# A change to a kernel

A Trainium2 kernel in raw Bass. Each change is traced through the code before it is run; then its result is given, and at the end why.

## The inputs

From the reference program:

~~~python
D_MODEL = 2048
BATCH = 1
SEQ = 512
DEPTH = 1
DEC_BATCH = 8
DEC_SEQ = 4
PAST_LEN = 4096
PAGE_SIZE = 128
N_META = 16
H_A = 4
DH_A = 128
D_A = H_A * DH_A
H_IDX = 16
D_IDX = 64
TOPK_MAX = 256
N_BUCKETS = 32
MAX_DIST = 128
Q_BLOCK = 128
H_B = 12
P_B = 64
D_B = H_B * P_B
N_B = 128
G_B = 2
CONV_W = 4
CONV_B = D_B + 2 * G_B * N_B
H_C = 6
DK_C = 128
DV_C = 128
D_C = H_C * DV_C
CONV_C = 2 * H_C * DK_C + H_C * DV_C
D_MIX = D_A + D_B + D_C
D_FF = 4 * D_MODEL
CHUNK = 64
EPS = 1e-6
ATTN_SCALE = DH_A ** -0.5
IDX_SCALE = (H_IDX * D_IDX) ** -0.5
SPLIT_SIZES = (D_A, D_A, D_A, H_IDX * D_IDX, D_IDX, H_IDX, D_B, CONV_B, H_B, CONV_C, D_C, H_C, H_C)
N_IN = sum(SPLIT_SIZES)
kernel_name = "hybrid_dsa_ssd_gdn_decode_step"
~~~

The reference program's inputs, by name, type and shape:

~~~text
x_prompt: float32 [1, 512, 2048]
x_sample: float32 [8, 4, 2048]
cache_k: float32 [1, 320, 128, 4, 128]
cache_v: float32 [1, 320, 128, 4, 128]
cache_kidx: float32 [1, 320, 128, 64]
page_table: int32 [8, 32]
state_ssm_conv: float32 [1, 8, 3, 1280]
state_ssm: float32 [1, 8, 12, 64, 128]
state_gdn_conv: float32 [1, 8, 3, 2304]
state_gdn: float32 [1, 8, 6, 128, 128]
meta_tokens: float32 [16, 2048]
rel_bias: float32 [32, 4]
norm_mix: float32 [1, 2048]
w_in: float32 [1, 2048, 7784]
q_norm: float32 [1, 128]
k_norm: float32 [1, 128]
ssm_conv_w: float32 [1, 4, 1280]
ssm_conv_b: float32 [1, 1280]
ssm_dt_bias: float32 [1, 12]
ssm_A_log: float32 [1, 12]
ssm_D: float32 [1, 12]
ssm_norm: float32 [1, 768]
gdn_conv_w: float32 [1, 4, 2304]
gdn_dt_bias: float32 [1, 6]
gdn_A_log: float32 [1, 6]
gdn_norm: float32 [1, 128]
w_out: float32 [1, 2048, 2048]
norm_mlp: float32 [1, 2048]
w_up: float32 [1, 2048, 8192]
w_down: float32 [1, 8192, 2048]
~~~

## The kernel

This version passes the check below. Parts that the changes do not touch are left out, as marked.

~~~python
from collections import namedtuple
from contextlib import ExitStack
import numpy as np
import concourse.bass as bass
from concourse import mybir
F32 = mybir.dt.float32
U32 = mybir.dt.uint32
I32 = mybir.dt.int32
ALU = mybir.AluOpType
ACT = mybir.ActivationFunctionType
AX = mybir.AxisListType
AP = bass.AP
P = 128
D = 2048
KT = D // P
SEQ, META = 512, 16
TP = SEQ + META
DB, DT = 8, 4
TS = DB * DT
TOK = TP + TS
HALF = TOK // 2
NT = [128, 128, 128, 128, TOK - 512]
TAIL = NT[4]
TAILP = TP - 512
HA, DH = 4, 128
DA = HA * DH
HI, DI = 16, 64
# ... lines 28 to 123 left out
class LoadAndNorm:
    def __init__(self, nc, dram, sb):
        self.nc, self.dram, self.sb = nc, dram, sb
    def enter(self, ctx, stage, ps):
        sem = lambda n: ctx.enter_context(self.nc.semaphore(f"ln_{n}"))
        sbuf = lambda n, s: ctx.enter_context(self.nc.sbuf_tensor(f"ln_{n}", s, F32))
# ... lines 130 to 138 left out
    def x_tok(self, i):
        if i < 3:
            return self.first3[:, i, :]
        flat = (self.stage if i == 3 else self.tile)[:, :, :].rearrange("p a b -> p (a b)")
# ... lines 143 to 180 left out
        h, sb = self.sb["h"], self.sb
# ... lines 182 to 198 left out
    def turn_out(self, dve):
        for i in range(5):
            for g in range(4):
                n = 4 * i + g
                dve.wait_ge(self.turned, n + 1)
                src = self.turn_ps[n % 4][:, :].rearrange("p (k t) -> p k t", k=4)[:, :, 0:NT[i]]
# ... lines 205 to 238 left out
class ConvAhead:
    def __init__(self, nc, dram, sb, first_load):
        self.nc, self.dram, self.sb, self.at = nc, dram, sb, first_load + DIRECT[0]
    def enter(self, ctx, stored, staged):
        sem = lambda n: ctx.enter_context(self.nc.semaphore(f"ca_{n}"))
        sbuf = lambda n, s: ctx.enter_context(self.nc.sbuf_tensor(f"ca_{n}", s, F32))
# ... lines 245 to 320 left out
    def finish(self, act, job):
# ... lines 322 to 328 left out
        src = AP(tensor=own.tensor, offset=own.offset, ap=[list(own.ap[0]), [7, DB], [1, DT]])
# ... lines 330 to 340 left out
        self.raw_in, self.hi_ready, self.split = (
            [ctx.enter_context(nc.semaphore(f"{tag}_{n}{q}")) for q in range(PARTS)] for n in ("raw_in", "hi_ready", "split"))
# ... lines 343 to 346 left out
def fetch_half(sp, dram, sb, ld, q, done):
    at, half = 0, ld.kn // PARTS
    for col, width in ld.segs:
        k0 = ld.k0 + half * q
        src = dram["w_in"][0, P * k0:P * (k0 + half), col:col + width]
# ... lines 352 to 354 left out
def project_in(nc, dram, sb, plan, tag, banks, side=None, front=None, ahead=None, weights=None, fetched=0, after=None):
    h, ring, raw = sb["h"], sb["w_ring"], sb["w_raw"]
    loads = loads_of(plan)
    N = len(loads)
    with ExitStack() as ctx:
        sem = lambda n: ctx.enter_context(nc.semaphore(f"{tag}_{n}"))
        stage = after.stage if after else ctx.enter_context(nc.sbuf_tensor(f"{tag}_stage", [P, 4, CH], F32))
        ps = [ctx.enter_context(nc.psum_tensor(f"{tag}_ps{n}", [P, CH], F32)) for n in range(banks)]
        weights = weights or Weights(ctx, nc, tag)
        raw_in, hi_ready, split = weights.raw_in, weights.hi_ready, weights.split
# ... lines 365 to 407 left out
        def low(eng, n):
            slot_free(eng, n)
            for q in range(PARTS):
                eng.wait_ge(raw_in[q], arrived(n))
                eng.wait_ge(hi_ready[q], n + 1)
                eng.tensor_tensor(f32r(ring[:, n % 2, 1, half_of(q, n)]), raw[:, q, whole(q, n)],
                                  ring[:, n % 2, 0, half_of(q, n)], ALU.subtract).then_inc(split[q], 1)
# ... lines 415 to 497 left out
        def _(act):
            def high(n):
                slot_free(act, n)
                for q in range(PARTS):
                    act.wait_ge(raw_in[q], arrived(n))
                    act.activation(f32r(ring[:, n % 2, 0, half_of(q, n)]), raw[:, q, whole(q, n)], ACT.Copy
                                   ).then_inc(hi_ready[q], 1)
# ... lines 505 to 600 left out
        self.eng, self.sem, self.n = eng, sem, 0
# ... lines 602 to 611 left out
def convolve(nc, dram, consts, sb):
    with ExitStack() as ctx:
        sem = lambda n: ctx.enter_context(nc.semaphore(n))
        sbuf = lambda n, s: ctx.enter_context(nc.sbuf_tensor(n, s, F32))
# ... lines 616 to 624 left out
        small = [ctx.enter_context(nc.psum_tensor(f"conv_small{n}", [P, P], F32)) for n in range(2)]
# ... lines 626 to 635 left out
        before = lambda at: sum(f in nth for f in strips[0:at])
# ... lines 637 to 645 left out
        raw, bias, alog = sbuf("g_raw", [P, 5, 24]), sbuf("g_bias", [P, 18]), sbuf("g_alog", [P, 18])
# ... lines 647 to 652 left out
        ps = ctx.enter_context(nc.psum_tensor("g_ps", [P, 5, 36], F32))
        pe_ps = ctx.enter_context(nc.psum_tensor("g_el", [P, 13, 18], F32))
        g_par_in, cleared, raw_in, g_chain, exp_u, ln_w, exp_b, rate_ready, g_ready, sums, cums, done = (
            sem(f"g_{n}") for n in ("par_in", "cleared", "raw_in", "chain", "exp_u", "ln_w", "exp_b", "rate_ready",
                                    "g_ready", "sums", "cums", "done"))
        za, wr, sq_ready, summed, root, wend_out = (sem(f"g_{n}") for n in ("za", "wr", "sq_ready", "summed", "root", "wend_out"))
# ... lines 659 to 721 left out
        def _(act):
            def silu(f):
# ... lines 724 to 729 left out
                src = AP(tensor=own.tensor, offset=own.offset, ap=[list(own.ap[0]), [7, DB], [1, DT]])
# ... lines 731 to 906 left out
def scans(nc, dram, consts, sb):
    with ExitStack() as ctx:
        sem = lambda n: ctx.enter_context(nc.semaphore(f"sc_{n}"))
        sbuf = lambda n, s: ctx.enter_context(nc.sbuf_tensor(f"sc_{n}", s, F32))
# ... lines 911 to 913 left out
        flat = lambda ps: ps[:, :, :].rearrange("p a b -> p (a b)")
# ... lines 915 to 1307 left out
        part = slice(384 * k, 384 * (k + 1))
# ... lines 1309 to 1314 left out
def scans_tail(nc, dram, sb):
    with ExitStack() as ctx:
        sem = lambda n: ctx.enter_context(nc.semaphore(f"tl_{n}"))
        sbuf = lambda n, s: ctx.enter_context(nc.sbuf_tensor(f"tl_{n}", s, F32))
# ... lines 1319 to 1322 left out
        flat = lambda ps: ps[:, :, :].rearrange("p a b -> p (a b)")
# ... lines 1324 to 1382 left out
        def _(pool):
# ... lines 1384 to 1420 left out
            for z in range(2):
                part = slice(PB * z, PB * (z + 1))
                src = sb["el"][part, 5:13, 0:12].rearrange("p b (q r) -> p q b r", r=2)[:, :, :, z]
# ... lines 1424 to 1711 left out
def gate_and_norm(nc, dram, sb):
    with ExitStack() as ctx:
        sem = lambda n: ctx.enter_context(nc.semaphore(f"gn_{n}"))
        mix, ss, yb, yc = sb["mix"], sb["gate_ss"], sb["y_ssd"], sb["y_gdn"]
        n, z, z_tail, sq = TAIL, sb["z"], sb["tm"][0:TAIL, 0, :], sb["sT"][0:TAIL, :]
        st_smp = sb["tm"][:, 2:4, :].rearrange("p i c -> p (i c)")[:, 0:DB * DBm].rearrange("p (b h e) -> p b h e", b=DB, h=HC)
        ps = [ctx.enter_context(nc.psum_tensor(f"gn_ps{n}", [P, 4, P], F32)) for n in range(8)]
# ... lines 1719 to 1783 left out
        def _(pe):
            for i in range(5):
# ... lines 1786 to 1788 left out
                for g in range(3):
# ... lines 1790 to 1792 left out
                    for x in range(4):
                        f = 4 * g + x
                        src = (yb if f < 6 else yc)[0:m, i, P * (f % 6):P * (f % 6 + 1)]
                        last = pe.transpose(ps[c % 8][:, x, 0:m], src, sb["ident"][0:m, 0:m])
                    last.then_inc(s["turned"], 1)
KB = 12
UNITS = D // P
# ... lines 1800 to 1805 stand in the diff
    due = [next(stream, None) for stream in streams]
    while any(at is not None for at in due):
        who = min((at, n) for n, at in enumerate(due) if at is not None)[1]
# ... lines 1809 to 1815 left out
def highs_at(n):
    return 9.0 if n == 1 else unit_at(n - 1) + 1.0
def logits_at(i, h):
# ... lines 1819 to 1824 stand in the diff
        sbuf = lambda n, s: ctx.enter_context(nc.sbuf_tensor(f"ao_{n}", s, F32))
        psum = lambda n: ctx.enter_context(nc.psum_tensor(f"ao_{n}", [P, CH], F32))
        att, qz = sbuf("att", [P, 9, TOK]), sbuf("qz", [P, 8, 2, TP])
        qT, kT, kiT = att[:, 0:HA, :], att[:, HA:2 * HA, :], att[:, 2 * HA, :]
        v_tok, wi, toe, causal = sbuf("v_tok", [P, 5, DA]), sbuf("wi", [P, 5, HI]), sbuf("toe", [P, HA, 640]), sbuf("causal", [P, P])
        qi4, wq, sel, selw = sbuf("qi4", [P, P]), sbuf("wq", [P, 2]), sbuf("sel", [P, META]), sbuf("selw", [P, 2, META])
# ... lines 1831 to 1838 stand in the diff
        ring, raw = (sb["ao_ring0"], sbuf("ring1", [P, 2, UW])), sb["ao_raw"]
        s_ps, t_ps, o_bank = [psum("s0"), psum("s1")], psum("t"), psum("o")
        o_ps = o_bank[:, :].rearrange("p (h d) -> p h d", h=HA)
        w_ps = [psum(f"w{n}") for n in range(4)]
        names = ("par_in", "wi_in", "wq_in", "ki_in", "chain", "copied", "w_scaled",
                 "qi4_ready", "blank",
                 "relu_out", "acc", "mask_ready", "bm_ready", "lg_ready", "lg_out", "exp_ready", "p_ready", "p_turned",
                 "pT_out", "pv", "o_out", "score", "sums_out",
# ... lines 1847 to 1852 stand in the diff
        f32r = lambda ap: ap.bitcast(F32R)
        rows, keys = [P, P, P, P, TAILP], [P * (i + 1) for i in range(4)] + [TP]
        blocks = lambda i: [(P * b, min(P, keys[i] - P * b)) for b in range(i + 1)]
        relus = lambda i, h: HI * (i - 1) + h
        half_of = lambda q: slice(UW // PARTS * q, UW // PARTS * (q + 1))
        WIDE = TP // 2
        wide = ((0, slice(0, WIDE)), (1, slice(WIDE, TP)))
# ... lines 1860 to 1871 left out
        def freed(eng, use):
# ... lines 1873 to 1875 left out
            if kind == "i":
                eng.wait_ge(s["relu_out"], relus(i, h) + 1)
            elif kind == "w":
                eng.wait_ge(s["relu_out"], relus(4, 0) + 2 * h + 2)
            elif kind == "s":
                eng.wait_ge(s["sums_out"], 1)
            else:
                eng.wait_ge(s["lg_out"], HA * i + h + 1)
# ... lines 1884 to 1886 left out
        def slot_free(eng, n):
            if n >= 2:
                eng.wait_ge(s["product"], 2 * (n - 1))
        block = ctx.enter_context(nc.Block())
        @block.sync
        def _(sp):
            new = dram["projN"]
            flat = lambda name: (dram[name].rearrange("a b t h d -> (a b t) (h d)") if len(dram[name].shape) == 5
# ... lines 1895 to 1897 left out
            def weights():
                for n in range(1, UNITS):
                    yield unit_at(n - 2) + 4 if n > 2 else 5.0 * (n - 1)
                    for q in range(PARTS):
                        sp.wait_ge(split[q], n)
                        sp.dma_start(raw[:, q, :].rearrange("p (k w) -> p k w", k=KB // PARTS),
                                     w_rows[q][:, :, P * n:P * (n + 1)]).then_inc(raw_in[q], 16)
# ... lines 1905 to 1923 left out
            def skewed(cols, done):
                skew = dram["skew"]
                for h in range(HA):
                    src = AP(tensor=skew.tensor, offset=skew[h].offset + 127 + cols.start, ap=[[767, P], [1, cols.stop - cols.start]])
                    sp.dma_start(toe[:, h, cols], src).then_inc(done, 16)
            def value_rows(i, done):
                tok = slice(P * i, P * i + NT[i])
                sp.dma_start(v_tok[0:NT[i], i, :], new[tok, N_V:N_V + DA]).then_inc(done, 16)
# ... lines 1932 to 1938 left out
            def late_inputs():
                queries(1)
                heads_of_att(slice(P, TOK), qk_in[1])
# ... lines 1942 to 1945 left out
            def tail_weights():
                yield 17.0
                for hh in range(8):
                    sp.dma_start(wq[META * hh:META * (hh + 1), :], new[512:TP, N_WI + 2 * hh:N_WI + 2 * hh + 2]
                                 ).then_inc(s["wq_in"], 16)
            def inputs():
                yield 80.0
# ... lines 1953 to 1958 stand in the diff
                        yield unit_at(n - 3) + 5
                        sp.wait_ge(s["added"], 2 * (n - 3))
                        sp.dma_start(x_t[:, n - 4, META:], xin[:, n % 4, :]).then_inc(x_out[n % 4], 16)
                    if n < UNITS:
                        yield (4.0, 4.1, 6.0, 6.1)[n] if n < 4 else unit_at(n - 3) + 8
                        if n >= 4:
                            sp.wait_ge(x_out[n % 4], 16 * (n // 4))
                        if n == 0:
# ... lines 1967 to 1976 stand in the diff
        def _(pe):
            def weights():
                for n in range(UNITS):
                    for k in range(KB):
# ... lines 1981 to 1987 left out
                        for a, b in ((0, 0), (0, 1), (1, 0)):
                            w = f32r(ring[n % 2][:, a, P * k:P * (k + 1)])
                            for half in range(2):
                                first, last = k == 0 and a == b == 0, k == KB - 1 and a == 1
                                if first and n >= 2:
                                    pe.wait_ge(s["added"], 2 * (n - 2) + half + 1)
# ... lines 1994 to 2163 left out
                        dve.tensor_tensor(dst, dst, w_ps[2 * (n % 2) + half][:, 0:HM], ALU.add).then_inc(s["added"], 1)
# ... lines 2165 to 2219 left out
                dve.tensor_copy(outT[:, :, P * i:P * i + rows[i]], o_ps[:, :, 0:rows[i]]).then_inc(s["o_out"], 1)
# ... lines 2221 to 2305 left out
class SampleKeys:
    GR, AHEAD, NG = 8, 4, PAST // 1024
    def __init__(self, nc, ctx, early, dram, consts, sb):
        self.nc, self.dram, self.consts, self.sb = nc, dram, consts, sb
        sem = lambda n: ctx.enter_context(nc.semaphore(f"sk_{n}"))
        sbuf = lambda n, s, t=F32: early.enter_context(nc.sbuf_tensor(f"sk_{n}", s, t, side="right"))
        part = lambda at, n: sb["early"][:, 512 * at:512 * (at + n)]
        self.raw = [part(n, 1) for n in range(self.AHEAD)]
# ... lines 2314 to 2318 left out
        self.stage = early.enter_context(nc.sbuf_tensor("pi_stage", [P, 4, CH], F32, side="right"))
# ... lines 2320 to 2329 left out
        s, sb, dram = self.s, self.sb, self.dram
# ... lines 2331 to 2343 left out
    def queries(self, sp, staged):
        for n in range(4):
            sp.wait_ge(self.stored[n], 16 * ((staged - n + 3) // 4))
        src = self.dram["projT"][0:(HI - 2) * DI, TP:TOK].rearrange("(h d) t -> d h t", d=DI)
# ... lines 2348 to 2355 left out
        s, sb = self.s, self.sb
# ... lines 2357 to 2429 left out
def sample_scores(nc, dram, consts, sb, keys, weights, loads):
    with ExitStack() as ctx:
        sem = lambda n: ctx.enter_context(nc.semaphore(f"ss_{n}"))
        sbuf = lambda n, s, t=F32: ctx.enter_context(nc.sbuf_tensor(f"ss_{n}", s, t))
# ... lines 2434 to 2442 left out
        raw, sign, q = keys.raw, keys.sign, keys.q_parts
# ... lines 2444 to 2458 left out
        def _(pool):
            def low(n, part):
                pool.wait_ge(weights.hi_ready[part], n + 1)
                pool.tensor_tensor(f32r(ring[:, n, 1, half_of_load(part, loads[n])]), w_raw[:, part, whole_of_load(loads[n])],
                                   ring[:, n, 0, half_of_load(part, loads[n])], ALU.subtract).then_inc(weights.split[part], 1)
# ... lines 2464 to 2590 left out
        self.nc, self.dram, self.sb = nc, dram, sb
# ... lines 2592 to 2599 left out
        s, sb, gains, ss, ps = self.s, self.sb, self.gains, self.ss, self.ps
        chosen, step = Chain(dve, self.chosen), Chain(dve, s["chain"])
        sc, best, idx, qkv = sb["ssc"], sb["best"], sb["idx"], sb["s_qkv"]
# ... lines 2603 to 2615 left out
                dve.tensor_reduce(ss, self.sq, AX.X, ALU.add).then_inc(s["summed"], 1)
# ... lines 2617 to 2629 left out
        s, sb, dram = self.s, self.sb, self.dram
# ... lines 2631 to 2706 left out
class AttendSample:
    dve_lows = DVE_LOWS
    def __init__(self, nc, dram, consts, sb):
        self.nc, self.dram, self.consts, self.sb = nc, dram, consts, sb
    def enter(self, ctx):
        nc = self.nc
        sbuf = lambda n, s, t=F32: ctx.enter_context(nc.sbuf_tensor(f"as_{n}", s, t))
# ... lines 2714 to 2733 left out
        small, pos_bank, dead_bank, self.o_ps = psum("small"), psum("pos_bank"), psum("dead_bank"), psum("o_bank")
# ... lines 2735 to 2781 left out
    def sync(self, sp, n):
# ... lines 2783 to 2791 left out
        if 0 <= i < 5:
            flat = lambda name: self.dram[name].rearrange("a b t h d -> (a b t) (h d)")
# ... lines 2794 to 2827 left out
        s, N, sb = self.s, self.N, self.sb
# ... lines 2829 to 2840 left out
        step(dve.tensor_copy(pos[:, 0:TOPS], sb["idx"][first, :]))
# ... lines 2842 to 2916 left out
                dve.tensor_reduce(self.ss[0:NT[i], :], self.sq[0:NT[i], :, :], AX.X, ALU.add).then_inc(s["summed"], 1)
# ... lines 2918 to 2990 left out
    def tensor(self, pe, place):
        s, sb, N, eye = self.s, self.sb, self.N, self.sb["ident"]
# ... lines 2993 to 3026 left out
        if place % 2 == 1 and 0 <= i < 5:
# ... lines 3028 to 3032 left out
            for x in range(2):
                for h in range(HA):
                    pe.transpose(self.turned_ps[x][:, P * h:P * h + n], self.qk[i % 3][0:n, DA * x + DH * h:DA * x + DH * (h + 1)],
# ... lines 3036 to 3048 left out
        if place == AT_OUT:
            pe.wait_ge(s["o_ready"], 1)
# ... lines 3051 to 3058 stand in the diff
GROUPS = UPS // GJ
IPS = D // (4 * P)
# ... lines 3061 to 3068 left out
def raw_slots():
    at = {"11": 2, "12": 0, "21": 1, "22": 3, "sum": 4, "spare": 5}
    out = []
    for _ in range(QUADS):
        out.append(at)
        at = {"11": at["spare"], "12": at["11"], "21": at["sum"], "22": at["21"], "sum": at["12"], "spare": at["22"]}
    return out
def output_and_mlp(nc, dram, sb):
    with ExitStack() as ctx:
# ... lines 3078 to 3099 stand in the diff
        rows = x[:, 4:16, :].rearrange("p k (a t) -> p (k a) t", a=2)
# ... lines 3101 to 3109 stand in the diff
                landed[q, name] = 16 * uses[slots[q][name]]
        def mix_row(a, r):
            return hc[:, r, a, 7, :] if r < 7 else hc[:, 6, a, 6, :]
# ... lines 3113 to 3118 left out
        def slot_free(eng, n):
            if n >= SLOTS:
                if n - SLOTS < OUT_PIECES:
                    eng.wait_ge(tile_done, 2 * (n - SLOTS + 1))
                else:
# ... lines 3124 to 3135 stand in the diff
                eng.wait_ge(s_done, 4 * q + {"S1": 1, "S3": 2, "S2": 3, "S4": 4}[NAMES[idx]])
            else:
                eng.wait_ge(raw_in[slots[q][NAMES[idx]]], landed[q, NAMES[idx]])
# ... lines 3139 to 3153 stand in the diff
                    src = up[kh][:, :, 2 * P * q + P * mh:2 * P * q + P * (mh + 1)]
                else:
# ... lines 3156 to 3162 stand in the diff
                elif q == 1:
                    sp.wait_ge(prepared, 8)
                else:
                    sp.wait_ge(lo, 6)
                load(q, "11")
                sp.wait_ge(lo, piece(q - 1, 2) + 1 if q else 7)
# ... lines 3169 to 3172 left out
                sp.wait_ge(lo, piece(q - 1, 3) + 1 if q else 8)
                load(q, "21")
                if q:
                    sp.wait_ge(lo, piece(q - 1, 4) + 1)
# ... lines 3177 to 3186 left out
            def load_hidden(g, c):
                slot, half = home(g, c)
                if g < 2:
                    sp.wait_ge(product, 7 * (UPS - 1) + MOVES.index(slot) + 1)
                else:
# ... lines 3192 to 3207 stand in the diff
                    sp.dma_start(x_t[:, 4 * part:4 * part + 4, META:], x[:, 4 * part:4 * part + 4, :]).then_inc(x_saved[part], 16)
            for q in range(QUADS):
                loads(q)
                if q == 0:
                    sp.wait_ge(added, 16)
                    sp.dma_start(x_t[:, 12:16, META:], x[:, 12:16, :]).then_inc(x_saved[3], 16)
                if 2 <= q < UPS + 2:
                    store_hidden(q - 2)
                if q == UPS + 1:
                    sp.wait_ge(x_saved[1], 16)
                    sp.dma_start(x[:, 4:8, :], x_t[:, 4:8, META:]).then_inc(x_back[1], 16)
                if q == UPS + 2:
                    for part in (2, 3):
                        sp.wait_ge(x_saved[part], 16)
                        sp.wait_ge(hid_out, 32 * UPS)
                        sp.dma_start(x[:, 4 * part:4 * part + 4, :], x_t[:, 4 * part:4 * part + 4, META:]
# ... lines 3224 to 3229 left out
        def _(pe):
            def add_squares(t):
                pe.wait_ge(sq_ready, t + 1)
# ... lines 3233 to 3235 left out
                last.then_inc(summed, 1)
            def out_tile(t):
                n, m = t // 2, t % 2
                if m == 0:
                    pe.wait_ge(lo, n + 1)
                if t >= 3:
                    pe.wait_ge(added, t - 2)
                for k in range(KA):
                    if t == 0:
                        pe.wait_ge(mix_lo, k + 1)
# ... lines 3246 to 3250 left out
                last.then_inc(tile_done, 1)
            def bank_ready(q, idx):
                up, b = q < UPS, 7 * (q - UPS)
                if idx == 0:
                    if q == 0:
                        pe.wait_ge(added, KT)
# ... lines 3257 to 3288 left out
            def down_product(q, idx):
                n, c = piece(q, idx), MOVES[idx]
                g, ip = divmod(q - UPS, IPS)
                slot, half = home(g, c)
                pe.wait_ge(lo, n + 1)
# ... lines 3294 to 3308 left out
            for q in range(QUADS):
                for idx in range(7):
                    if q < UPS:
                        up_product(q, idx)
                        if q == idx == 0:
                            add_squares(KT - 2)
                            add_squares(KT - 1)
# ... lines 3316 to 3327 left out
        def _(dve):
            def low(n):
                dve.wait_ge(hi, n + 1)
# ... lines 3331 to 3337 stand in the diff
                        dve.wait_ge(lo, piece(q - 1, 5) + 1)
                    else:
                        dve.wait_ge(prepared, 8)
                    arrived("21")
                    arrived("22")
                    dve.tensor_tensor(at["sum"], at["21"], at["22"], ALU.add).then_inc(s_done, 1)
# ... lines 3344 to 3347 left out
                elif which == "S2":
                    dve.wait_ge(s_done, 4 * q + 2)
                    dve.wait_ge(lo, piece(q, 0) + 1)
                    dve.tensor_tensor(at["11"], at["sum"], at["11"], ALU.subtract).then_inc(s_done, 1)
                else:
                    dve.wait_ge(s_done, 4 * q + 3)
                    dve.wait_ge(lo, piece(q, 1) + 1)
                    dve.tensor_tensor(at["12"], at["12"], at["11"], ALU.subtract).then_inc(s_done, 1)
            def add_tile(t):
                dve.wait_ge(x_in[t // 4], 16)
                dve.wait_ge(tile_done, t + 1)
                b = 2 * (t % 3)
                dve.tensor_tensor(tile2(t), tile2(t), ps[:, b:b + 2, 0:HM], ALU.add).then_inc(added, 1)
            def combos(n):
                tp, even, odd = temp(n), tile2(2 * n), tile2(2 * n + 1)
                g0, g1 = sb["g_mlp"][:, 2 * n:2 * n + 1], sb["g_mlp"][:, 2 * n + 1:2 * n + 2]
                dve.wait_ge(added, 2 * n + 2)
                dve.wait_ge(base, n + 1)
# ... lines 3366 to 3368 left out
                dve.scalar_tensor_tensor(out=tp[:, 1, :], in0=even[:, 1, :], scalar=g0, in1=tp[:, 0, :], op0=ALU.mult,
                                         op1=ALU.subtract).then_inc(t_made, 1)
                dve.wait_ge(t_made, 4 * n + 1)
                dve.scalar_tensor_tensor(out=tp[:, 2, :], in0=odd[:, 1, :], scalar=g1, in1=tp[:, 1, :], op0=ALU.mult,
                                         op1=ALU.subtract).then_inc(t_made, 1)
                dve.wait_ge(t_made, 4 * n + 2)
                dve.tensor_tensor(tp[:, 3, :], tp[:, 2, :], tp[:, 0, :], ALU.subtract).then_inc(t_made, 1)
                dve.scalar_tensor_tensor(out=tp[:, 4, :], in0=odd[:, 0, :], scalar=g1, in1=tp[:, 2, :], op0=ALU.mult,
                                         op1=ALU.subtract).then_inc(t_made, 1)
            def plain_lows(n):
                tp, odd = temp(n), tile2(2 * n + 1)
                dve.wait_ge(plain_hi, 2 * n + 1)
                dve.tensor_tensor(f32r(hc[:, 0, 1, n, :]), tp[:, 0, :], hc[:, 0, 0, n, :], ALU.subtract)
                dve.wait_ge(plain_hi, 2 * n + 2)
                dve.scalar_tensor_tensor(out=f32r(hc[:, 1:3, 1, n, :]), in0=odd, scalar=sb["g_mlp"][:, 2 * n + 1:2 * n + 2],
                                         in1=hc[:, 1:3, 0, n, :], op0=ALU.mult, op1=ALU.subtract).then_inc(plain_lo, 1)
# ... lines 3385 to 3393 left out
            def join(q, idx):
                if idx == 1:
# ... lines 3396 to 3401 left out
                    dve.tensor_tensor(hs[:, H11, :], ps[:, 2, 0:HM], p1, ALU.add).then_inc(joined, 1)
# ... lines 3403 to 3405 left out
                elif idx == 5:
                    dve.wait_ge(product, 7 * q + 6)
                    dve.tensor_tensor(hs[:, H12, :], ps[:, 4, 0:HM], u2, ALU.add).then_inc(joined, 1)
# ... lines 3409 to 3427 left out
            def gather(q, idx):
# ... lines 3429 to 3431 left out
                dve.wait_ge(product, 7 * q + idx + 1)
                if q > UPS or idx:
                    dve.wait_ge(gathered, 7 * (q - UPS) + idx)
# ... lines 3435 to 3451 stand in the diff
                add_tile(2 * n + 1)
                if n:
                    plain_lows(n - 1)
# ... lines 3455 to 3458 left out
            for n in range(piece(0, 2), piece(QUADS, 3)):
# ... lines 3460 to 3485 left out
                if q == 0 and idx == 4:
                    dve.wait_ge(rooted, 1)
                    dve.reciprocal(rstd, rstd).then_inc(rstd_ready, 1)
                    dve.wait_ge(rstd_ready, 1)
# ... lines 3490 to 3493 left out
            for n in range(20):
# ... lines 3495 to 3498 left out
                dve.tensor_copy(y_tok(i)[0:KEPT[i], 512 * c:512 * (c + 1)], ps[0:KEPT[i], n % BANKS, :]).then_inc(tm_out, 1)
        @block.scalar
        def _(act):
            def high(n):
                slot_free(act, n)
                source_ready(act, n)
                act.activation(f32r(ring[:, n % SLOTS, 0, :]), source(n), ACT.Copy).then_inc(hi, 1)
            def square(t):
                act.wait_ge(added, t + 1)
                if t >= 2:
                    act.wait_ge(summed, t - 1)
                act.activation(square_tile(t), x[:, t, :], ACT.Square).then_inc(sq_ready, 1)
            def plain_highs(n):
                g0, g1 = sb["g_mlp"][:, 2 * n:2 * n + 1], sb["g_mlp"][:, 2 * n + 1:2 * n + 2]
                act.wait_ge(added, 2 * n + 2)
                if n == 0:
                    act.wait_ge(mix_lo, KA)
                if n >= 2:
                    act.wait_ge(prepared, n - 1)
                act.activation(temp(n)[:, 0, :], x[:, 2 * n, 0:HM], ACT.Copy, scale=g0).then_inc(base, 1)
                act.activation(f32r(hc[:, 0, 0, n, :]), x[:, 2 * n, 0:HM], ACT.Copy, scale=g0).then_inc(plain_hi, 1)
                act.activation(f32r(hc[:, 1:3, 0, n, :]), tile2(2 * n + 1), ACT.Copy, scale=g1).then_inc(plain_hi, 1)
            def combo_highs(n):
                act.wait_ge(t_made, 4 * n + 4)
                end = 6 if n == 6 else 7
                act.activation(f32r(hc[:, 3:end, 0, n, :]), temp(n)[:, 1:end - 2, :], ACT.Copy).then_inc(t_hi, 1)
                if n == 7:
                    act.activation(f32r(hc[:, 6, 0, 6, :]), temp(6)[:, 4, :], ACT.Copy).then_inc(t_hi, 1)
            def copy_out(q, idx):
# ... lines 3528 to 3535 left out
                act.activation(dst, ps[:, bank_of(q, idx), 0:HM], ACT.Copy).then_inc(copied, 1)
# ... lines 3537 to 3539 left out
            def hidden_highs(q):
# ... lines 3541 to 3543 left out
                else:
                    act.wait_ge(x_saved[2], 16)
                    act.wait_ge(x_saved[3], 16)
# ... lines 3547 to 3561 stand in the diff
                if n:
                    combo_highs(n - 1)
                square(2 * n + 1)
                plain_highs(n)
            combo_highs(OUT_PIECES - 1)
            for n in range(piece(0, 2), piece(QUADS, 3)):
                q, idx = divmod(n - OUT_PIECES, 7)
                done_q, done = divmod(n - OUT_PIECES - 3, 7)
                if n == piece(0, 3):
                    act.wait_ge(summed, KT)
                    act.activation(rstd.rearrange("p (a t) -> p a t", a=2), ps[:, 6:8, 0:HM], ACT.Sqrt,
                                   bias=sb["eps"][:, 0:1], scale=1.0 / D).then_inc(rooted, 1)
                if 0 <= done_q < UPS and done in (0, 2, 3, 4, 6):
                    copy_out(done_q, done)
                if q < QUADS:
                    high(n)
# ... lines 3578 to 3581 left out
            for i in range(5):
                act.wait_ge(tm_out, 4 * i + 4)
                yp, ys, stage = dram["y_prompt"][0], dram["y_sample"].rearrange("b t d -> (b t) d"), y_tok(i)
# ... lines 3585 to 3590 left out
def build(nc, dram, consts):
    with ExitStack() as ctx:
        dram["attT"] = nc.dram_tensor("attT", (P, 9 * TOK), F32).ap()
        dram["convT"] = nc.dram_tensor("convT_scratch", (P, len(AHEAD), TOK), F32).ap()
        dram["hid"] = nc.dram_tensor("hid_scratch", (P, UPS * 14 * HM), F32).ap()
        sbuf = lambda n, s, t=F32: ctx.enter_context(nc.sbuf_tensor(n, s, t))
        sb = {}
        for name, cols in (("ident", P), ("ones", P), ("eps", 1)):
            sb[name] = sbuf(name, [P, cols])
# ... lines 3600 to 3606 stand in the diff
            @block.sync
            def _(sp):
                sp.dma_start(sb["ident"][:, :], consts["c_ident"]).then_inc(const_in, 16)
# ... lines 3610 to 3615 left out
        with ExitStack() as projection:
            own = lambda n, s, t=F32: projection.enter_context(nc.sbuf_tensor(n, s, t))
            sb["h"], sb["w_ring"] = own("h", [P, 2, KT, TOK]), own("w_ring", [P, 2, 2, CHUNK_W])
# ... lines 3619 to 3621 left out
            own = lambda n, s, t=F32: projection.enter_context(nc.sbuf_tensor(f"sm_{n}", s, t))
            for name, shape in (("c_rows", [P, R_OWN + NROW]), ("c_toks", [2 * TS, T_NEWPOS + DT])):
                sb[name] = own(name, shape)
            early = projection.enter_context(ExitStack())
            sb["early"] = early.enter_context(nc.sbuf_tensor("early", [P, 3 * D], F32, side="right"))
# ... lines 3627 to 3640 left out
        with ExitStack() as mixers:
            own = lambda n, s: mixers.enter_context(nc.sbuf_tensor(n, s, F32))
            for name, shape in (("g", [P, 5, 18]), ("dt", [P, 5, 12]), ("beta", [P, 5, 6]), ("cum", [P, 5, 36]),
# ... lines 3644 to 3646 left out
                sb[name] = own(name, shape)
            with ExitStack() as inputs:
                own = lambda n, s: inputs.enter_context(nc.sbuf_tensor(n, s, F32))
                for name, shape in (("tm", [P, 5, TM_COLS]), ("bcT", [P, 4, TOK]), ("sT", [P, DBm]), ("st", [P, HC, P]),
                                    ("kq_tail", [P, HC, 2, TAIL]), ("atT_tail", [P, HC, TAIL]), ("ttT_tail", [P, HC, TAIL])):
                    sb[name] = own(name, shape)
                convolve(nc, dram, consts, sb)
                scans(nc, dram, consts, sb)
                for name, shape in (("s_nat", [P, DB, 6, NB]), ("z", [P, 2, 2 * DBm]), ("norm_b", [P, DBm]), ("norm_c", [P, DK]),
                                    ("gate_ss", [P, 5, 8])):
                    sb[name] = own(name, shape)
                clear_semaphores(nc, sb)
                scans_tail(nc, dram, sb)
                clear_semaphores(nc, sb)
                sb["mix"] = handed.enter_context(nc.sbuf_tensor("mix", [P, KB, TOK], F32, side="right"))
                sb["ao_raw"] = handed.enter_context(nc.sbuf_tensor("ao_raw", [P, PARTS, UW // PARTS], F32, side="right"))
                sb["ao_ring0"] = handed.enter_context(nc.sbuf_tensor("ao_ring0", [P, 2, UW], F32, side="right"))
# ... lines 3664 to 3669 stand in the diff
        output_and_mlp(nc, dram, sb)
_INS = ["x_prompt", "x_sample", "cache_k", "cache_v", "cache_kidx", "page_table", "state_ssm_conv", "state_ssm",
        "state_gdn_conv", "state_gdn", "meta_tokens", "rel_bias", "norm_mix", "w_in", "q_norm", "k_norm",
        "ssm_conv_w", "ssm_conv_b", "ssm_dt_bias", "ssm_A_log", "ssm_D", "ssm_norm", "gdn_conv_w", "gdn_dt_bias",
        "gdn_A_log", "gdn_norm", "w_out", "norm_mlp", "w_up", "w_down"]
_LAID_OUT = ("norm_mix", "norm_mlp", "ssm_conv_w", "ssm_conv_b", "gdn_conv_w", "state_ssm_conv", "state_gdn_conv")
_OUTS = [
    ("y_prompt", (1, SEQ, D)), ("y_sample", (DB, DT, D)),
    ("k_prompt", (1, 1, TP, HA, DH)), ("v_prompt", (1, 1, TP, HA, DH)), ("kidx_prompt", (1, 1, TP, DI)),
# ... lines 3679 to 3684 left out
def kernel(**inputs):
# ... lines 3686 to 3690 left out
    arrays, dram, consts = {}, {}, {}
    def given(name, a):
        arrays[name] = a
        return nc.dram_tensor(name, a.shape, _mybir.dt.from_np(a.dtype), kind="ExternalInput").ap()
# ... lines 3695 to 3711 left out
    for name, shape in _OUTS:
        dram[name] = nc.dram_tensor(f"out_{name}", shape, F32, kind="ExternalOutput").ap()
    dram["projT"] = nc.dram_tensor("projT", (R_CONV + NCONV * P, TOK), F32).ap()
    dram["projN"] = nc.dram_tensor("projN", (TOK, NTM), F32).ap()
    dram["skew"] = nc.dram_tensor("skew", (HA, P * 768), F32).ap()
    dram["q_rows"] = nc.dram_tensor("q_rows", (TS, DA), F32).ap()
    dram["xT"] = nc.dram_tensor("xT_scratch", (P, KT * TOK), F32).ap()
    dram["mixT"] = nc.dram_tensor("mixT_scratch", (P, KT * TOK), F32).ap()
# ... lines 3720 to 3722 left out
~~~

## The check

Each version is built for the chip and then run in the instruction-level simulator with its race detector on. The run must end, and the outputs must be finite and agree with the reference within bounds. A version can fail by a data race, a semaphore race, a deadlock, NaN or inf, wrong values, a read of memory that it has not written, or a refusal by the build. The simulator fills memory that was never written with NaN and refuses most reads of bytes that still belong to an earlier tile.

## Change 1, to the kernel above

~~~diff
--- before.py
+++ after.py
@@ -1800,6 +1800,9 @@
 TM = TOK - META
 UW = KB * P
 HM = (TOK - META) // 2
+KA = DA // P
+PIECE = 1024
+MIX_AT = 4 * TP + 4 * TM
 def kept_half(h):
     return slice(h * HM, (h + 1) * HM)
 def in_time(*streams):
@@ -1819,6 +1822,8 @@
     return when(0, 4 * h + 1.2) if i == 0 else when(i + 1, 4 * h + 1.7) if i < 4 else when(5, 1 + h)
 def weights_at(i, h):
     return logits_at(i, h) + (1.5 if i == 0 else 2.8 if i == 4 else 2 * AS_PER[i + 1])
+def out_piece(dram, n):
+    return dram["w_out"][0, 0:DA, :].rearrange("(k p) n -> p k n", p=P)[:, :, 2 * P * n:2 * P * (n + 1)]
 def attend_and_project(nc, dram, consts, sb):
     with ExitStack() as ctx:
         sem = lambda n: ctx.enter_context(nc.semaphore(f"ao_{n}"))
@@ -1831,8 +1836,8 @@
         mix = sb["mix"]
         reused, relu = mix[:, :, :].rearrange("p k t -> p (k t)"), sbuf("relu", [P, 2, TP])
         bm, lg = (reused[:, 2 * TP * x:2 * TP * (x + 1)].rearrange("p (x t) -> p x t", x=2) for x in range(2))
-        outT = reused[:, 4 * TP:8 * TP].rearrange("p (h t) -> p h t", h=HA)
-        xin = reused[:, 8 * TP:8 * TP + 4 * TM].rearrange("p (x t) -> p x t", x=4)
+        xin = reused[:, 4 * TP:MIX_AT].rearrange("p (x t) -> p x t", x=4)
+        outT = reused[:, MIX_AT:MIX_AT + HA * TOK].rearrange("p (h t) -> p h t", h=HA)
         sc, best = sbuf("sc", [P, 3, TP]), sbuf("best", [P, 2, 8])
         mx, den, pT = sbuf("mx", [P, 2]), sbuf("den", [P, 2]), sbuf("pT", [P, 2, 512])
         mh = sbuf("mh", [P, 2, KB, TM])
@@ -1847,6 +1852,7 @@
                  "h_hi", "h_lo", "product", "added")
         s = {n: sem(n) for n in names}
         qi_in = [sem(f"qi_in{n}") for n in range(3)]
+        out_in, samples_in = sem("out_in"), sem("samples_in")
         x_in, x_out = ([sem(f"{n}{q}") for q in range(4)] for n in ("x_in", "x_out"))
         raw_in, hi_ready, split = sb["ao_raw_in"], sb["ao_hi_ready"], sb["ao_split"]
         qk_in, toe_in, v_in = ([sem(f"{n}{x}") for x in range(2)] for n in ("qk_in", "toe_in", "v_in"))
@@ -1953,6 +1959,10 @@
                 for dst, tok, c, n in (("v_prompt", slice(0, TP), N_V, DA), ("v_sample", slice(TP, TOK), N_V, DA),
                                        ("kidx_prompt", slice(0, TP), N_KI, DI), ("kidx_sample", slice(TP, TOK), N_KI, DI)):
                     sp.dma_start(flat(dst), new[tok, c:c + n]).then_inc(s["copied"], 16)
+                for n in range(2):
+                    sp.dma_start(sb["om_raw"][:, n, :].rearrange("p (k w) -> p k w", k=KA), out_piece(dram, n)).then_inc(out_in, 16)
+                sp.dma_start(outT[:, :, TP:TOK], dram["mixT"].rearrange("p (k t) -> p k t", k=KT)[:, 0:HA, TP:TOK]
+                             ).then_inc(samples_in, 16)
             def x_tiles():
                 for n in range(UNITS + 4):
                     if n >= 4:
@@ -1967,10 +1977,9 @@
                             sp.wait_ge(s["h_lo"], KB)
                         sp.dma_start(xin[:, n % 4, :], x_t[:, n, META:]).then_inc(x_in[n % 4], 16)
             in_time(weights(), inputs(), x_tiles(), tail_weights())
-            sp.wait_ge(s["o_out"], 5)
-            for h in range(HA):
-                sp.dma_start(dram["mixT"][:, TOK * h:TOK * h + TP], outT[:, h, :]).then_inc(sb["mix_saved"], 16)
             sp.wait_ge(s["copied"], 64)
+            sp.wait_ge(out_in, 32)
+            sp.wait_ge(samples_in, 16)
             for n in range(4):
                 sp.wait_ge(x_out[n], 16 * UNITS // 4)
         @block.tensor
@@ -3051,8 +3060,6 @@
             pe.transpose(self.t_ps, self.o[:, :], eye[:, :]).then_inc(s["o_turned"], 1)
 BANKS = 8
 KEPT = [128, 128, 128, 128, TS]
-KA = DA // P
-PIECE = 1024
 OUT_PIECES = D // (2 * P)
 UPS = FF // (2 * P)
 GJ = 4
@@ -3078,22 +3085,25 @@
         sem = lambda n: ctx.enter_context(nc.semaphore(f"om_{n}"))
         sbuf = lambda n, s: ctx.enter_context(nc.sbuf_tensor(f"om_{n}", s, F32))
         x, hc, ring = sbuf("x", [P, KT, TM]), sbuf("hc", [P, 7, 2, 8, HM]), sbuf("ring", [P, SLOTS, 2, PIECE])
-        raw, small = sbuf("raw", [P, 6, PIECE]), sbuf("small", [P, 5 * HM])
+        late, small = sbuf("late", [P, 4, PIECE]), sbuf("small", [P, 5 * HM])
+        raw = lambda slot: sb["om_raw"][:, slot, :] if slot < 2 else late[:, slot - 2, :]
+        mix = sb["mix"][:, :, :].rearrange("p k t -> p (k t)")[:, MIX_AT:MIX_AT + HA * TOK].rearrange("p (h t) -> p h t", h=HA)
         ps = ctx.enter_context(nc.psum_tensor("om_ps", [P, BANKS, CH], F32))
         raw_in = [sem(f"raw_in{n}") for n in range(6)]
         hid_in = [[sem(f"hid_in{b}_{c}") for c in range(7)] for b in range(2)]
         x_in, x_saved, x_back = ([sem(f"{n}{q}") for q in range(4)] for n in ("x_in", "x_saved", "x_back"))
         y_out = [sem(f"y_out{i}") for i in range(5)]
-        (mix_in, mix_hi, mix_lo, hi, lo, tile_done, added, sq_ready, summed, sums_done, rooted, rstd_ready, base, t_made, plain_hi, plain_lo,
+        (mix_hi, mix_lo, hi, lo, tile_done, added, sq_ready, summed, sums_done, rooted, rstd_ready, base, t_made, plain_hi, plain_lo,
          t_hi, prepared, s_done, product, copied, joined, scaled, squared, h_made, h_hi, h_lo, hid_out, gathered, tm_turned, tm_out) = (
-            sem(n) for n in ("mix_in", "mix_hi", "mix_lo", "hi", "lo", "tile_done", "added", "sq_ready", "summed", "sums_done",
+            sem(n) for n in ("mix_hi", "mix_lo", "hi", "lo", "tile_done", "added", "sq_ready", "summed", "sums_done",
                              "rooted", "rstd_ready", "base", "t_made", "plain_hi", "plain_lo", "t_hi", "prepared", "s_done", "product",
                              "copied", "joined", "scaled", "squared", "h_made", "h_hi", "h_lo", "hid_out", "gathered",
                              "tm_turned", "tm_out"))
         f32r = lambda ap: ap.bitcast(F32R)
-        flat = raw[:, :, :].rearrange("p a b -> p (a b)")
-        mix = flat[:, 3 * PIECE:3 * PIECE + KA * TM].rearrange("p (r t) -> p r t", t=HM)
-        temp = lambda n: flat[:, 3 * PIECE + 5 * HM * (n % 2):3 * PIECE + 5 * HM * (n % 2 + 1)].rearrange("p (r t) -> p r t", t=HM)
+        flat = late[:, :, :].rearrange("p a b -> p (a b)")
+        mix_half = lambda r: mix[:, r // 2, META + HM * (r % 2):META + HM * (r % 2 + 1)]
+        mix_pair = lambda k: mix[:, k, META:TOK].rearrange("p (a t) -> p a t", a=2)
+        temp = lambda n: flat[:, PIECE + 5 * HM * (n % 2):PIECE + 5 * HM * (n % 2 + 1)].rearrange("p (r t) -> p r t", t=HM)
         square_tile = lambda t: small[:, TM * (t % 2):TM * (t % 2 + 1)]
         rstd = small[:, 0:TM]
         p1, u2, p5 = (small[:, TM + HM * n:TM + HM * (n + 1)] for n in range(3))
@@ -3101,9 +3111,10 @@
         hs, hsplit, u3 = rows[:, 0:8, :], rows[:, 8:22, :].rearrange("p (a c) t -> p a c t", a=2), rows[:, 22, :]
         hid = dram["hid"].rearrange("p (g c a j t) -> p g c a j t", g=GROUPS, c=7, a=2, j=GJ)
         tile2 = lambda t: x[:, t, :].rearrange("p (a t) -> p a t", a=2)
-        y_tok = lambda i: flat[:, D * (i % 3):D * (i % 3 + 1)]
+        early = sb["om_raw"][:, :, :].rearrange("p a b -> p (a b)")
+        y_tok = lambda i: early if i % 3 == 0 else flat[:, D * (i % 3 - 1):D * (i % 3)]
         slots = raw_slots()
-        landed, uses = {}, [3, 3, 2, 0, 0, 0]
+        landed, uses = {}, [2, 2, 2, 0, 0, 0]
         for q in range(QUADS):
             for name in ("11", "12", "21", "22"):
                 uses[slots[q][name]] += 1
@@ -3124,12 +3135,13 @@
                     eng.wait_ge(product, n - SLOTS - OUT_PIECES + 1)
         def source(n):
             if n < OUT_PIECES:
-                return raw[:, n % 3, :]
+                return raw(n % 3)
             q, idx = divmod(n - OUT_PIECES, 7)
-            return raw[:, slots[q][("11", "12", "11", "sum", "21", "12", "22")[idx]], :]
+            return raw(slots[q][("11", "12", "11", "sum", "21", "12", "22")[idx]])
         def source_ready(eng, n):
             if n < OUT_PIECES:
-                eng.wait_ge(raw_in[n % 3], 16 * (n // 3 + 1))
+                if n >= 2:
+                    eng.wait_ge(raw_in[n % 3], 16 * (n // 3 + (n % 3 == 2)))
                 return
             q, idx = divmod(n - OUT_PIECES, 7)
             if NAMES[idx][0] == "S":
@@ -3139,15 +3151,13 @@
         block = ctx.enter_context(nc.Block())
         @block.sync
         def _(sp):
-            out = dram["w_out"][0, 0:DA, :].rearrange("(k p) n -> p k n", p=P)
             up = dram["w_up"][0].rearrange("(k two p) n -> two p k n", two=2, p=P)
             down = dram["w_down"][0].rearrange("(j two p) n -> two p j n", two=2, p=P)
             x_t = dram["xT"].rearrange("p (k t) -> p k t", k=KT)
             def load_out(n):
                 if n >= 3:
                     sp.wait_ge(lo, n - 2)
-                sp.dma_start(raw[:, n % 3, :].rearrange("p (k w) -> p k w", k=KA), out[:, :, 2 * P * n:2 * P * (n + 1)]
-                             ).then_inc(raw_in[n % 3], 16)
+                sp.dma_start(raw(n % 3).rearrange("p (k w) -> p k w", k=KA), out_piece(dram, n)).then_inc(raw_in[n % 3], 16)
             def load(q, name):
                 mh, kh = int(name[0]) - 1, int(name[1]) - 1
                 if q < UPS:
@@ -3156,7 +3166,7 @@
                     g, ip = divmod(q - UPS, IPS)
                     src = down[kh][:, GJ * g:GJ * (g + 1), 4 * P * ip + 2 * P * mh:4 * P * ip + 2 * P * (mh + 1)]
                 slot = slots[q][name]
-                sp.dma_start(raw[:, slot, :].rearrange("p (k w) -> p k w", k=src.shape[1]), src).then_inc(raw_in[slot], 16)
+                sp.dma_start(raw(slot).rearrange("p (k w) -> p k w", k=src.shape[1]), src).then_inc(raw_in[slot], 16)
             def loads(q):
                 if q >= 2:
                     sp.wait_ge(lo, piece(q - 2, 6) + 1)
@@ -3192,16 +3202,13 @@
                     sp.wait_ge(product, 7 * (UPS + IPS * (g - 1) - 1) + MOVES.index(c) + 1)
                 sp.wait_ge(hid_out, 32 * GJ * (g + 1))
                 sp.dma_start(hc[:, slot, :, GJ * half:GJ * (half + 1), :], hid[:, g, c, :, :, :]).then_inc(hid_in[g % 2][c], 16)
-            load_out(0)
-            load_out(1)
-            sp.wait_ge(sb["mix_saved"], 16 * HA)
-            mix_t = dram["mixT"].rearrange("p (k t) -> p k t", k=KT)
-            sp.dma_start(flat[:, 3 * PIECE:3 * PIECE + KA * TM].rearrange("p (k t) -> p k t", k=KA), mix_t[:, 0:KA, META:]
-                         ).then_inc(mix_in, 16)
-            for part in range(4):
+            def load_x(part):
                 sp.dma_start(x[:, 4 * part:4 * part + 4, :], x_t[:, 4 * part:4 * part + 4, META:]).then_inc(x_in[part], 16)
+            load_x(0)
             for n in range(2, OUT_PIECES):
                 load_out(n)
+                if n < 5:
+                    load_x(n - 1)
                 if n % 2:
                     part = n // 2 - 1
                     sp.wait_ge(added, 4 * (part + 1))
@@ -3331,7 +3338,7 @@
                 dve.tensor_tensor(f32r(ring[:, n % SLOTS, 1, :]), source(n), ring[:, n % SLOTS, 0, :], ALU.subtract
                                   ).then_inc(lo, 1)
             def sums(q, which):
-                at = {name: raw[:, slot, :] for name, slot in slots[q].items()}
+                at = {name: raw(slot) for name, slot in slots[q].items()}
                 arrived = lambda name: dve.wait_ge(raw_in[slots[q][name]], landed[q, name])
                 if which == "S1":
                     if q:
@@ -3435,17 +3442,16 @@
                 if q - UPS in (1, 2, 3) and idx == 0:
                     dve.wait_ge(x_back[ip], 16)
                 dve.tensor_tensor(dst, dst, ps[:, b:b + 2, 0:HM], ALU.add).then_inc(gathered, 1)
-            dve.wait_ge(mix_in, 16)
+            low(0)
             for k in range(KA):
                 dve.wait_ge(mix_hi, k + 1)
                 if k < 3:
-                    dve.tensor_tensor(f32r(hc[:, 2 * k:2 * k + 2, 1, 7, :]), mix[:, 2 * k:2 * k + 2, :],
+                    dve.tensor_tensor(f32r(hc[:, 2 * k:2 * k + 2, 1, 7, :]), mix_pair(k),
                                       hc[:, 2 * k:2 * k + 2, 0, 7, :], ALU.subtract).then_inc(mix_lo, 1)
                 else:
-                    dve.tensor_tensor(f32r(mix_row(1, 6)), mix[:, 6, :], mix_row(0, 6), ALU.subtract)
-                    dve.tensor_tensor(f32r(mix_row(1, 7)), mix[:, 7, :], mix_row(0, 7), ALU.subtract).then_inc(mix_lo, 1)
-                if k < 2:
-                    low(k)
+                    dve.tensor_tensor(f32r(mix_row(1, 6)), mix_half(6), mix_row(0, 6), ALU.subtract)
+                    dve.tensor_tensor(f32r(mix_row(1, 7)), mix_half(7), mix_row(0, 7), ALU.subtract).then_inc(mix_lo, 1)
+            low(1)
             for n in range(OUT_PIECES):
                 add_tile(2 * n)
                 low(n + 2)
@@ -3547,15 +3553,13 @@
                 act.activation(f32r(hsplit[:, 0, 0, :]), hs[:, 0, :], ACT.Copy).then_inc(h_hi, 1)
                 act.activation(f32r(hsplit[:, 0, 1:7, :]), hs[:, 2:8, :], ACT.Copy).then_inc(h_hi, 1)
             high(0)
-            act.wait_ge(mix_in, 16)
             for k in range(KA):
                 if k < 3:
-                    act.activation(f32r(hc[:, 2 * k:2 * k + 2, 0, 7, :]), mix[:, 2 * k:2 * k + 2, :], ACT.Copy).then_inc(mix_hi, 1)
+                    act.activation(f32r(hc[:, 2 * k:2 * k + 2, 0, 7, :]), mix_pair(k), ACT.Copy).then_inc(mix_hi, 1)
                 else:
-                    act.activation(f32r(mix_row(0, 6)), mix[:, 6, :], ACT.Copy)
-                    act.activation(f32r(mix_row(0, 7)), mix[:, 7, :], ACT.Copy).then_inc(mix_hi, 1)
-                if k == 0:
-                    high(1)
+                    act.activation(f32r(mix_row(0, 6)), mix_half(6), ACT.Copy)
+                    act.activation(f32r(mix_row(0, 7)), mix_half(7), ACT.Copy).then_inc(mix_hi, 1)
+            high(1)
             for n in range(OUT_PIECES):
                 square(2 * n)
                 high(n + 2)
@@ -3600,7 +3604,6 @@
         sb["g_mix"], sb["g_mlp"] = sbuf("g_mix", [P, KT]), sbuf("g_mlp", [P, KT])
         sb["gathered"] = [ctx.enter_context(nc.semaphore(f"gathered{n}")) for n in range(RING + 13)]
         sb["states_saved"] = ctx.enter_context(nc.semaphore("states_saved"))
-        sb["mix_saved"] = ctx.enter_context(nc.semaphore("mix_saved"))
         const_in = sb["const_in"] = ctx.enter_context(nc.semaphore("const_in"))
         sb["n_const"] = 4
         with nc.Block() as block:
@@ -3664,6 +3667,7 @@
                 for name in ("raw_in", "hi_ready", "split"):
                     sb[f"ao_{name}"] = [handed.enter_context(nc.semaphore(f"ao_{name}{q}")) for q in range(PARTS)]
                 gate_and_norm(nc, dram, sb)
+        sb["om_raw"] = ctx.enter_context(nc.sbuf_tensor("om_raw", [P, 2, PIECE], F32))
         attend_and_project(nc, dram, consts, sb)
         handed.close()
         clear_semaphores(nc, sb)
~~~

### Trace

**Step 1. Hunks in order.**
- Helpers: `KA`, `PIECE`, `MIX_AT = 4*TP + 4*TM` and `out_piece` move up or appear.
- Attend: `xin` and `outT` swap places inside `mix`, and `outT` becomes TOK wide. New semaphores `out_in`, `samples_in`.
- Attend SP: two w_out DMAs into `om_raw`, and one DMA of mixT sample columns into `outT[:, :, TP:TOK]`. The store of outT to mixT goes, with the `o_out >= 5` wait and `mix_saved`.
- Output: `raw` is split into `om_raw` (slots 0, 1) and `late` (slots 2 to 5). `mix` is read straight from `sb["mix"]`, `mix_in` goes, and `temp`, `y_tok`, `uses` and `source_ready` are re-indexed.
- SP: `load_x` is spread over the pieces.
- DVE and ACT: low/high of pieces 0 and 1 are moved around the mix loop.
- Build: `mix_saved` goes, and `om_raw` is allocated before attend.

**Step 2. Layout inside mix.** TP=528, TOK=560, TM=544, HM=272. mix has 12·560=6720 words. bm and lg fill 0..2112. xin is 2112..2112+2176=4288=MIX_AT. outT is 4288..4288+2240=6528, below 6720. The parts are disjoint. The DVE line `outT[:, :, P*i:P*i+rows[i]]` reaches column 512+16=528, and the DMA fills 528..560. All 560 columns are written, by the names the later phase maps to the same offset.

**Step 3. Does the sample DMA overwrite mix data still being split?** outT now covers words of k=7 to 11 of the original mix. The DMA is issued in `inputs()` after `yield 80.0`. `x_tiles` at time 4.0 runs `sp.wait_ge(s["h_lo"], KB)` on the same SP stream. in_time takes the smallest due time, so that wait stands earlier, and each low needs its high. The DMA is ordered. The DVE copy into outT for i=0 is preceded by logits of four heads (offsets up to about 13) and weights after them on PE. Its own waits sit in left-out lines; nothing printed places it before the twelve splits finish.

**Step 4. Who wrote mixT's sample columns?** AttendSample is a side of an earlier projection: attend's PSUM tensors s0, s1, t, o and w0 to w3 already take eight banks, so AttendSample's own banks cannot live there too. Its store therefore belongs to an earlier block. The exact completion wait is left out. `mix_saved` counted only the four removed stores (16·HA), so its removal takes the matching increments and wait together.

**Step 5. Space in attend, in bytes.** att 20160, qz 33792, v_tok 10240, wi 320, toe 10240, causal and qi4 1024, wq/sel/selw 200, relu 4224, sc 6336, best/mx/den 80, pT 4096, mh 52224, ring1 12288: 155224. Handed: mix 26880, ao_raw 6144, ring0 12288: 45312. Base: 512+512+4+64+64=1156. om_raw 8192. The total is 209884. 224 KiB less the 16 KiB carveout gives about 208 KiB, so about 3 KB remain, apart from anything in left-out lines.

**Step 6. Space in output.** x 34816, hc 121856, late 16384, small 5440, om_raw 8192, base 1156: 187844 plus 8192 per ring slot. The old raw of 24576 equals 16384+8192, so the total is unchanged.

**Step 7. mix is read after `handed.close()`. What lies on its bytes?** mix is the first handed tensor shown on the right, so its outT part spans about limit−9728 to limit−768, that is 203264..212224. With three ring slots the left side is: base and om_raw to 9348, x to 44164, hc to 166020, ring to 190596, late to 206980, small to 212420. So the live part of mix overlaps the end of late and nearly all of small. x, hc, ring, om_raw and late[0] (190596..194692) stay clear of it, so load_x, load_out(2), high(0) and the hc writes are harmless.

**Step 8. Who first writes late's end or small?** `square(0)` writes small after `added >= 1`. That needs tile_done 1, and PE for t=0 waits `mix_lo, k + 1` for k=0..3. So mix_lo=4 precedes the write, and each mix_lo followed its mix_hi. temp(0) and temp(1) (bytes 194692..205572) are first written in `plain_highs`, after added and, at n=0, `act.wait_ge(mix_lo, KA)`. Slots 3 to 5 get DMAs only in loads(0), after SP has waited for added 12. Every overwrite follows the last read of mix.

**Step 9. Is mix complete at the new block?** SP waits `samples_in` 16 and `out_in` 32 before leaving attend; both are full totals, so sharing `out_in` between two DMAs is safe. The DVE copy of outT has no printed consumer wait now. It is separated by the end of the Block and by clear_semaphores, across which sb tensors already pass between phases. The Trainium skill does not say what a Block's end does; no printed line lets the next block start while DVE still works.

**Step 10. Piece counts.** OUT_PIECES=8. In-block loads: slot 0 for n=3, 6; slot 1 for n=4, 7; slot 2 for n=2, 5. This matches uses [2,2,2]. Waits: n=2→16, 3→16, 4→16, 5→32, 6→32, 7→32. Each equals the total issued so far on that slot's semaphore. Reloading slot 0 waits lo≥1, which is low(0).

**Step 11. Deadlock by hand.** ACT: high(0), mix highs, high(1), square(0). DVE: low(0) on hi 1, mix lows, low(1) on hi 2, add_tile(0). PE tile 0 needs lo 1 and mix_lo 4. SP: x0, piece 2, x1, piece 3 (lo 1), x2, then added 4. Tile 3 is added after low(3), whose piece is already issued. Piece 4 and x3 follow. At n=5 SP waits added 8, where low(5) has its load issued just before; tiles 4 to 7 need x1. At n=7 added 12 needs piece 7 and x2, both issued. No cycle appears.

**Step 12. Operands.** mix_pair(k) is [P,2,272], ending at 16+544=560, against hc[:, 2k:2k+2, ·, 7, :]. mix_half(6) and (7) are the halves of k=3. All are fp32 SBUF from partition 0, legal for ACT and DVE. out_piece gives [P,4,256]=1024 words. y_tok: early is 2048 words; flat takes 0..2048 and 2048..4096.

**Step 13. Weighing.** The riskiest access is the read of mix after its release, under small and late. `act.wait_ge(mix_lo, KA)` and PE's mix_lo waits close it. What remains are the left-out lines: the DVE waits before outT, uses of mix_saved, and small tensors in attend. The forecast is a pass.

Verdict before the run: it passes the check (chance of passing: 76 in 100).

### Result

The version passed the check. It also gave the right result on a Trainium2 chip.

## Why change 1 passed

A near version read memory that it had not written, or went out of bounds:

~~~text
RuntimeError: Attempt to read data for sbuf tensor om_mix_17828 (id: 186) accessed memory that's potentially conflicting with
  - mix (line 3664, 
~~~

From that version to this one:

~~~diff
--- before.py
+++ after.py
@@ -3088,5 +3088,5 @@
         late, small = sbuf("late", [P, 4, PIECE]), sbuf("small", [P, 5 * HM])
         raw = lambda slot: sb["om_raw"][:, slot, :] if slot < 2 else late[:, slot - 2, :]
-        mix = nc.alloc_sbuf_tensor_at("om_mix", [P, KA, TOK], F32, offset=sb["mix_at"] + 4 * MIX_AT)
+        mix = sb["mix"][:, :, :].rearrange("p k t -> p (k t)")[:, MIX_AT:MIX_AT + HA * TOK].rearrange("p (h t) -> p h t", h=HA)
         ps = ctx.enter_context(nc.psum_tensor("om_ps", [P, BANKS, CH], F32))
         raw_in = [sem(f"raw_in{n}") for n in range(6)]
@@ -3663,5 +3663,4 @@
                 clear_semaphores(nc, sb)
                 sb["mix"] = handed.enter_context(nc.sbuf_tensor("mix", [P, KB, TOK], F32, side="right"))
-                sb["mix_at"] = nc.sbuf_top
                 sb["ao_raw"] = handed.enter_context(nc.sbuf_tensor("ao_raw", [P, PARTS, UW // PARTS], F32, side="right"))
                 sb["ao_ring0"] = handed.enter_context(nc.sbuf_tensor("ao_ring0", [P, 2, UW], F32, side="right"))
~~~

The place where this could most easily have broken is the output phase's read of the attention result after `handed.close()`. The data was written through `mix`: by the DVE copy into `outT`, and by the `samples_in` DMA into `outT[:, :, TP:TOK]`. The passing version reads it back through the same tensor, as `sb["mix"][:, :, :].rearrange("p k t -> p (k t)")[:, MIX_AT:MIX_AT + HA * TOK]`, words 4288 to 6528, which is what attend wrote.

The near version made a new tensor, `om_mix`, with `alloc_sbuf_tensor_at` at `sb["mix_at"] + 4 * MIX_AT`, and recorded `mix_at` from `nc.sbuf_top`. Nothing is written under the name `om_mix` in the printed lines. The simulator refused the read because the bytes potentially conflict with `mix`. The rule that decides comes from the check and the message: most reads of bytes that still belong to an earlier tile are refused, this one among them. That is about which tensor owns the bytes, so nothing here says the near version's values were wrong; no chip run of it is shown.

The second danger is overwriting. `late` and `small` may share those bytes, but `act.wait_ge(mix_lo, KA)` and PE's `pe.wait_ge(mix_lo, k + 1)` put their first writes there after the last read of `mix`.

The trace in hindsight. The forecast was right. Steps 7 and 8 decided it: the released bytes are read before anything is written over them. The trace did not say that reading through the writing tensor itself is what the simulator needs; the near run shows that.

Step 8 is false in "Slots 3 to 5 get DMAs only in loads(0)". By `raw_slots`, loads(0) fills slots 2, 0, 1 and 3; apart from `temp`, which shares their bytes, slot 4 is first written by the DVE sum, and slot 5 by a load for q=1. All come later, so the conclusion holds.

Step 4 guessed where the sample store stands, step 7 assumed three ring slots, and step 9 rested on how a Block ends. The pass settles the values and the ordering of those doubts for this run, but not the ring count.

To carry over. When a phase reads SBUF data left by an earlier phase after its tensor was released, check that it reads through the tensor that wrote it and that every new tensor that covers those bytes first writes them after the last read.
